# A change to a kernel

A Trainium2 kernel in Tile. Each change is traced through the code before it is run; then its result is given, and at the end why.

## The inputs

From the reference program:

~~~python
D_MODEL = 1024
BATCH = 1
SEQ = 1024
DEPTH = 2
DEC_BATCH = 1
DEC_SEQ = 32
PAST_LEN = 128
CHUNK = 64
N_A = DEPTH // 2
N_B = DEPTH - N_A
D_MIX = D_MODEL
CONV_W = 3
N_HEADS = 16
HEAD_DIM = D_MODEL // N_HEADS
D_ATT = N_HEADS * HEAD_DIM
D_FF = 2816
Q_BLOCK = 128
EPS = 1e-6
kernel_name = "yoco_shortconv_fox_convffn_step"
_drawn_inputs = setup_inputs
def setup_inputs(seed: int = 0) -> dict:
    key = jax.random.key(seed)
    ks = jax.random.split(key, 24)
    f32 = jnp.float32
    nrm = lambda k, shape, s: jax.random.normal(k, shape, f32) * s
    gain = lambda k, shape: 1.0 + 0.01 * jax.random.normal(k, shape, f32)
    w_kv = nrm(ks[9], (D_MODEL, 2 * D_ATT + N_HEADS), D_MODEL ** -0.5)
    w_kv = w_kv.at[:, 2 * D_ATT:].multiply(0.1)
    return {
        "x_prompt": nrm(ks[0], (BATCH, SEQ, D_MODEL), 1.0),
        "x_sample": nrm(ks[1], (DEC_BATCH, DEC_SEQ, D_MODEL), 1.0),
        "state_conv_a": nrm(ks[2], (N_A, DEC_BATCH, CONV_W - 1, D_MIX), 1.0),
        "state_ffn_conv": nrm(ks[3], (DEPTH, DEC_BATCH, CONV_W - 1, 2 * D_FF), 1.0),
        "cache_k": nrm(ks[4], (DEC_BATCH, PAST_LEN, N_HEADS, HEAD_DIM), 1.0),
        "cache_v": nrm(ks[5], (DEC_BATCH, PAST_LEN, N_HEADS, HEAD_DIM), 1.0),
        "cache_logf": jax.nn.log_sigmoid(4.0 + 0.1 * jax.random.normal(ks[6], (DEC_BATCH, PAST_LEN, N_HEADS), f32)),
        "a_norm": gain(ks[7], (N_A, D_MODEL)),
        "w_a_in": nrm(ks[8], (N_A, D_MODEL, 3 * D_MIX), D_MODEL ** -0.5),
        "a_conv_w": nrm(ks[10], (N_A, CONV_W, D_MIX), CONV_W ** -0.5),
        "w_a_out": nrm(ks[11], (N_A, D_MIX, D_MODEL), D_MIX ** -0.5),
        "kv_norm": gain(ks[12], (D_MODEL,)),
        "w_kv": w_kv,
        "b_f": 4.0 + 0.1 * jax.random.normal(ks[13], (N_HEADS,), f32),
        "b_norm": gain(ks[14], (N_B, D_MODEL)),
        "w_q": nrm(ks[15], (N_B, D_MODEL, D_ATT), D_MODEL ** -0.5),
        "w_o": nrm(ks[16], (N_B, D_ATT, D_MODEL), D_ATT ** -0.5),
        "ffn_norm": gain(ks[17], (DEPTH, D_MODEL)),
        "w_ffn_up": nrm(ks[18], (DEPTH, D_MODEL, 2 * D_FF), D_MODEL ** -0.5),
        "ffn_conv_w": nrm(ks[19], (DEPTH, CONV_W, 2 * D_FF), CONV_W ** -0.5),
        "w_ffn_down": nrm(ks[20], (DEPTH, D_FF, D_MODEL), D_FF ** -0.5),
        "final_norm": gain(ks[21], (D_MODEL,)),
    }
def setup_inputs(seed=0):
    import zlib
    import numpy as np
    out = dict(_drawn_inputs(seed))
    spreads = {}
    factors = {'cache_logf': 200.0,
     'a_norm': 3.829,
     'kv_norm': 157.76,
     'b_norm': 200.0,
     'ffn_norm': 26.765,
     'final_norm': 163.425,
     'cache_k': 29.063,
     'cache_v': 37.474}
    for name, (base, spread) in spreads.items():
        noise = np.random.default_rng([zlib.crc32(name.encode()), seed]).standard_normal(out[name].shape)
        drawn = base * np.exp(spread * noise) if base else spread * noise
        out[name] = __import__('jax').numpy.asarray(drawn.astype(out[name].dtype))
    for name, factor in factors.items():
        out[name] = (out[name] * factor).astype(out[name].dtype)
    return out
~~~

## The kernel

This version passes the check below. Parts that the changes do not touch are left out, as marked.

~~~python
from contextlib import ExitStack, contextmanager
from itertools import zip_longest
import numpy as np
import concourse.bass as bass
import concourse.bacc as bacc
import concourse.tile as tile
from concourse import mybir
from concourse.bass_utils import run_bass_kernel_spmd
from concourse.masks import make_identity
F32 = mybir.dt.float32
BF = mybir.dt.bfloat16
F32R = mybir.dt.float32r
AF = mybir.ActivationFunctionType
OP = mybir.AluOpType
D = 1024
SEQ = 1024
DEC = 32
PAST = 128
HEADS = 16
HD = 64
DFF = 2816
EPS = 1e-6
TT = SEQ + DEC
S0 = SEQ
PAD = 2
TC = TT + PAD
CA = ((0, 384), (384, 768), (768, TT))
LO, HI = slice(0, 64), slice(64, 128)
HALF = ((LO, HI), (HI, LO))
CH = ((0, 352), (352, 704), (704, TT))
ENDS = tuple((i, i + TT // 4) for i in range(0, TT, TT // 4))
NK = D // 128
NF = DFF // 128
NP = HEADS // 2
SLOTS = 17
NEG = -3.0e38
ORDER = (0, 2, 1, 3)
BANKS = dict(d=(3, 512), s=(2, 1024), o=(1, 512))
WIDE = ''.join(t * n for t, (n, _) in BANKS.items())
AHEAD = 30
MATMULS = 6
def spread(c, before, less=0):
    cut = [(max(c[0], a), min(c[1], b), i) for i, (a, b) in enumerate(((0, SEQ), (SEQ, TT)), 1)]
    if not before:
        return [(slice(*c), slice(*c))]
    return [(slice(a, b), slice(a + i * before - less, b + i * before - less)) for a, b, i in cut if a < b]
class Net:
    def __init__(self, ctx, tc, a):
        self.tc, self.nc, self.a = tc, tc.nc, a
        self.xp = ctx.enter_context(tc.tile_pool(name="xp", bufs=3 * NK))
        self.np_ = ctx.enter_context(tc.tile_pool(name="np", bufs=1))
        self.wp = ctx.enter_context(tc.tile_pool(name="wp", bufs=2))
        self.cp = ctx.enter_context(tc.tile_pool(name="cp", bufs=1))
        self.sm = ctx.enter_context(tc.tile_pool(name="sm", bufs=2))
        self.ps = ctx.enter_context(tc.tile_pool(name="ps", bufs=1, space=bass.MemoryType.PSUM))
        self.dr = ctx.enter_context(tc.tile_pool(name="dr", bufs=1, space=bass.MemoryType.DRAM))
        self.wide = True
        self.turn = 0
        self.xd = self.dr.tile([NK, 128, TT], F32, name="xd")
        self.last = []
        self.ready = []
    def keep(self, name, shape=None, dt=F32):
        return self.xp.tile(shape or [128, TT], dt, name=name, tag="x")
    def slot(self, name, shape=None, dt=F32, tag="slot", bufs=None):
        return self.ph.tile(shape or [128, TT], dt, name=name, tag=tag, **({"bufs": bufs} if bufs else {}))
    def temp(self, name):
        return self.slot(name, None, F32, *self.temps)
    @contextmanager
    def phase(self, bufs, temps=("slot", None)):
        self.temps = temps
        with self.tc.tile_pool(name="ph", bufs=bufs) as self.ph:
            yield
    def bank(self, tag):
        n, w = BANKS[tag]
        return self.ps.tile([128, w], F32, name="pb_" + tag, tag=tag, bufs=n)
    def dbank(self):
        if not self.wide:
            return self.bank("d")
        tag = WIDE[self.turn % len(WIDE)]
        self.turn += 1
        return self.bank(tag)
    def const(self, name, src, shape):
        t = self.cp.tile(shape, F32, name=name)
        self.nc.sync.dma_start(t, src)
        return t
    def consts(self):
        nc, a = self.nc, self.a
        self.gain = self.const("gain", a["gains"], [128, 6, NK])
        self.kq = self.cp.tile([128, 2, NK], F32, name="kq")
        nc.vector.tensor_copy(self.kq[:, 0], self.gain[:, 2])
        nc.vector.tensor_scalar(self.kq[:, 1], self.gain[:, 3], HD ** -0.5, None, op0=OP.mult)
        self.ident = self.cp.tile([128, 128], F32, name="ident")
        make_identity(nc, self.ident)
        self.ones = self.cp.tile([128, 128], F32, name="ones")
        nc.vector.memset(self.ones, 1.0)
        self.epst = self.cp.tile([128, 1], F32, name="epst")
        nc.vector.memset(self.epst, EPS)
    def weights(self, src, gain=None, keep=False, cuts=((0, 8),)):
        nc = self.nc
        raw = self.wp.tile([128, NK, 128], F32, name="wraw", bufs=1)
        src = src.rearrange("p (k c) -> p k c", c=128)
        for i, j in cuts:
            nc.sync.dma_start(raw[:, i:j], src[:, i:j])
        if gain is not None:
            n = 128 // len(gain)
            for i, g in enumerate(gain):
                cs = slice(i * n, (i + 1) * n)
                nc.gpsimd.tensor_mul(raw[:, :, cs], raw[:, :, cs], g[:, :, None].to_broadcast([128, NK, n]))
        h, l = (self.keep(n, [128, NK, 128], F32R) if keep else self.wp.tile([128, NK, 128], F32R, name=n)
                for n in ("wh", "wl"))
        for i, j in cuts:
            nc.scalar.activation(h[:, i:j], raw[:, i:j], AF.Copy)
            nc.vector.tensor_sub(l[:, i:j], raw[:, i:j], h[:, i:j].bitcast(F32))
        return h, l
    def split(self, src, name, gain=None, keep=True, cuts=((slice(0, TT), slice(0, TT)),)):
        nc = self.nc
        h, l = ((self.keep if keep else self.slot)(name + i, dt=F32R) for i in "hl")
        for d, p in cuts:
            if gain is None:
                self.high = nc.scalar.activation(h[:, d], src[:, p], AF.Copy)
                nc.vector.tensor_sub(l[:, d], src[:, p], h[:, d].bitcast(F32))
            else:
                self.high = nc.scalar.activation(h[:, d], src[:, p], AF.Copy, scale=gain)
                nc.vector.scalar_tensor_tensor(l[:, d], src[:, p], gain, h[:, d].bitcast(F32),
                                               op0=OP.mult, op1=OP.subtract)
        return h, l
    def chain(self, ps, w, xs, c, ks=None):
        nc = self.nc
        n = len(xs)
        for i in ks or range(n):
            (xh, xl), (wh, wl) = xs[i], w[i]
            nc.tensor.matmul(ps, wh, xh[:, c[0]:c[1]], start=(i == 0), stop=False)
            nc.tensor.matmul(ps, wh, xl[:, c[0]:c[1]], start=False, stop=False)
            nc.tensor.matmul(ps, wl, xh[:, c[0]:c[1]], start=False, stop=(i == n - 1))
    def start(self, acc, fresh):
        self.acc, self.fresh, self.raws, self.rs = acc, fresh, [], None
    def outer(self, w, xs, cuts):
        ps = [self.dbank()[:, :c[1] - c[0]] for c in cuts]
        for k in range(NK):
            for t, c in zip(ps, cuts):
                self.chain(t, w, xs, c, range(k, k + 1))
        return ps
    def unit(self, src, xs, dst, before=0):
        nc = self.nc
        h, l = self.ready.pop(0) if self.ready else self.weights(src)
        w = [(h[:, k], l[:, k]) for k in range(NK)]
        if self.fresh:
            for t, c in zip(self.outer(w, xs, CH), CH):
                for p, d in spread(c, before):
                    nc.scalar.activation(dst[:, d], t[:, p.start - c[0]:p.stop - c[0]], AF.Copy)
            self.raws.append((dst, before))
            self.fresh -= 1
            if not self.fresh:
                self.settle()
            return
        for c in CH:
            ps = self.dbank()[:, :c[1] - c[0]]
            self.chain(ps, w, xs, c)
            for p, d in spread(c, before):
                nc.vector.tensor_mul(dst[:, d], ps[:, p.start - c[0]:p.stop - c[0]], self.rs[:, p])
    def settle(self):
        for r, c in self.rstd(self.acc):
            for t, before in self.raws:
                for p, d in spread(c, before):
                    self.nc.vector.tensor_mul(t[:, d], t[:, d], r[:, p.start - c[0]:p.stop - c[0]])
    def square_add(self, x, acc, m, hurry=False):
        nc = self.nc
        n = x.shape[-1]
        if m == 0:
            nc.scalar.activation(acc, x, AF.Square)
        else:
            sq = self.temp("sq")[:, :n]
            nc.scalar.activation(sq, x, AF.Square)
            (nc.vector if hurry or m == NK - 1 else nc.gpsimd).tensor_add(acc, acc, sq)
    def rstd(self, acc, cuts=CH):
        nc = self.nc
        out = self.rs = self.np_.tile([128, TT], F32, name="rstd")
        w, e = self.temp("half"), self.temp("step")
        for c in cuts:
            cs = slice(*c)
            ps = self.dbank()[:, :c[1] - c[0]]
            nc.tensor.matmul(ps, self.ones, acc[:, cs], start=True, stop=True)
            nc.scalar.activation(e[:, cs], ps, AF.Sqrt, bias=self.epst, scale=1.0 / D)
            nc.vector.tensor_scalar(w[:, cs], ps, -0.5 / D, -0.5 * EPS, op0=OP.mult, op1=OP.add)
            nc.vector.reciprocal(out[:, cs], e[:, cs])
            nc.vector.tensor_mul(e[:, cs], out[:, cs], out[:, cs])
            nc.vector.tensor_mul(e[:, cs], e[:, cs], w[:, cs])
            nc.vector.scalar_tensor_tensor(out[:, cs], e[:, cs], 1.5, out[:, cs], op0=OP.add, op1=OP.mult)
            yield out[:, cs], c
    def finish(self, units, acts, x):
        nc, g = self.nc, len(acts)
        ws = [self.weights(u, keep=True) for u in units]
        acc = self.np_.tile([128, TT], F32, name="acc")
        norm = self.rstd(acc, ENDS)
        for c in ENDS:
            cs, n = slice(*c), c[1] - c[0]
            self.turn = WIDE.index("o")
            for m in range(NK):
                w = [tuple(t[:, i % 8] for t in ws[i // 8]) for i in range(m * g, m * g + g)]
                ps = self.bank("ds"[m % 2])[:, :n]
                self.chain(ps, w, acts, c)
                nc.vector.tensor_add(x[m][:, cs], x[m][:, cs], ps)
                self.square_add(x[m][:, cs], acc[:, cs], m, True)
            r, _ = next(norm)
            per = 2
            for m in range(0, NK, per):
                y = self.keep("y", [128, per, n])
                for i in range(per):
                    gain = self.gain[:, 5, m + i:m + i + 1]
                    if c is ENDS[-1] and m + per < NK:
                        nc.vector.scalar_tensor_tensor(y[:, i], x[m + i][:, cs], gain, r, op0=OP.mult, op1=OP.mult)
                    else:
                        nc.scalar.activation(y[:, i], x[m + i][:, cs], AF.Copy, scale=gain)
                        nc.gpsimd.tensor_mul(y[:, i], y[:, i], r)
                nc.sync.dma_start(self.a["o_y"][m:m + per, :, cs].rearrange("m p c -> p m c"), y)
    def halo(self, u, st):
        v = bass.AP(tensor=u.tensor, offset=u.offset, ap=[u.ap[0], [SEQ + PAD, 2], [1, PAD]])
        self.nc.gpsimd.tensor_copy(v, st.rearrange("p (a b) -> p a b", b=2))
    def tail(self, dst, u):
        v = bass.AP(tensor=u.tensor, offset=u.offset + SEQ, ap=[u.ap[0], [PAD + DEC, 2], [1, PAD]])
        self.nc.gpsimd.tensor_copy(dst.rearrange("p (a b) -> p a b", b=2), v)
    def conv(self, u, w):
        nc = self.nc
        y = self.slot("y", [128, TC])
        nc.scalar.activation(y, u[:, 0:TC], AF.Copy, scale=w[:, 0:1])
        nc.vector.scalar_tensor_tensor(y, u[:, 1:1 + TC], w[:, 1:2], y, op0=OP.mult, op1=OP.add)
        nc.vector.scalar_tensor_tensor(y, u[:, 2:2 + TC], w[:, 2:3], y, op0=OP.mult, op1=OP.add)
        return y
    def down(self, units, acts, x, done=None):
        for _ in self.down_steps(units, acts, x, done):
            pass
    def down_steps(self, units, acts, x, done=None):
        nc = self.nc
        g = len(acts)
        tiles = {}
        def wt(i):
            if i // 8 not in tiles:
                tiles[i // 8] = self.weights(units[i // 8])
            h, l = tiles[i // 8]
            return h[:, i % 8], l[:, i % 8]
        for m in range(NK):
            w = [wt(m * g + k) for k in range(g)]
            for c in CH:
                ps = self.dbank()
                self.chain(ps[:, :c[1] - c[0]], w, acts, c)
                nc.vector.tensor_add(x[m][:, c[0]:c[1]], x[m][:, c[0]:c[1]], ps[:, :c[1] - c[0]])
                yield
            if done:
                done(m)
    def normed(self, x, name, gain, first=False):
        acc = self.np_.tile([128, TT], F32, name="acc")
        parts = {}
        def f(m):
            parts[m] = self.split(x[m], name, None if gain is None else self.gain[:, gain, m:m + 1],
                                  cuts=[(slice(*c),) * 2 for c in (CH if first and m == 0 else ((0, TT),))])
            with self.tc.issue_after(self.high.ins):
                self.square_add(x[m], acc, m)
        return f, acc, parts
    def pipeline(self, n, group, make, down, done):
        acts, pend = [], None
        first = n % group
        groups = [list(range(first))] if first else []
        groups += [list(range(i, i + group)) for i in range(first, n, group)]
        for gi, g in enumerate(groups):
            mine = []
            for j, i in enumerate(g):
                mine.append(make(i))
                if j == 0 and pend and not (gi == len(groups) - 1):
                    down(*pend, None)
                    pend = None
            if pend:
                down(*pend, None)
            pend = (gi, mine)
        down(*pend, done)
    def convs(self, state, taps, n):
        t = self.slot("cv", [128, 11, n])
        st, cw, out = (t[:, i:j].rearrange("p i n -> p (i n)").rearrange("p (n i) -> p n i", n=n)
                       for i, j in ((0, 4), (4, 7), (7, 11)))
        self.nc.sync.dma_start(st, state)
        self.nc.sync.dma_start(cw, taps)
        return st, cw, out
    def mixer(self, x, parts, done):
        a, nc = self.a, self.nc
        xs = [parts[k] for k in range(NK)]
        st, cw, out = self.convs(a["st_a"], a["cw_a"], NK)
        def make(t):
            gc = self.slot("gc")
            self.unit(a["w_in"][NK + t], xs, gc)
            u = self.slot("u", [128, TC + PAD])
            self.unit(a["w_in"][2 * NK + t], xs, u, PAD)
            for p, d in spread((0, TT), PAD):
                nc.vector.tensor_mul(u[:, d], u[:, d], gc[:, p])
            self.halo(u, st[:, t])
            self.tail(out[:, t], u)
            y = self.conv(u, cw[:, t])
            gb = self.slot("gb")
            self.unit(a["w_in"][t], xs, gb)
            for p, d in spread((0, TT), PAD, PAD):
                nc.vector.tensor_mul(y[:, d], y[:, d], gb[:, p])
            return self.split(y, "act", keep=False, cuts=spread((0, TT), PAD, PAD))
        def down(gi, acts, done):
            self.down(a["w_out"][4 * gi:4 * gi + 4], acts, x, done)
        self.pipeline(NK, 4, make, down, done)
        nc.sync.dma_start(a["o_conv_a"], out)
    def ffn(self, l, x, parts, done):
        a, nc = self.a, self.nc
        xs = [parts[k] for k in range(NK)]
        st, cw, out = self.convs(a["st_f"][l], a["cw_f"][l], 2 * NF)
        def up(t):
            u = self.slot("u", [128, TC + PAD])
            self.unit(a["w_up"][l, t], xs, u, PAD)
            return u
        def convolved(u, t):
            self.halo(u, st[:, t])
            self.tail(out[:, t], u)
            return self.conv(u, cw[:, t])
        def make(t):
            g = up(t)
            v = up(NF + t) if self.fresh else None
            g = convolved(g, t)
            nc.scalar.activation(g, g, AF.Silu)
            v = convolved(v or up(NF + t), NF + t)
            nc.vector.tensor_mul(v, v, g)
            return self.split(v, "act", keep=False, cuts=spread((0, TT), PAD, PAD))
        def down(gi, acts, done):
            u = gi * 4 - 2 if gi else 0
            (self.down if done or gi < NF // 4 else self.finish)(a["w_down"][l, u:u + len(acts)], acts, x,
                                                                 *([done] if done else []))
        self.pipeline(NF, 4, make, down, done)
        nc.sync.dma_start(a["o_conv_f"][l], out)
    def masks(self):
        nc = self.nc
        jp = self.keep("jp", [128, 128], mybir.dt.int32)
        nc.gpsimd.iota(jp, pattern=[[1, 128]], base=0, channel_multiplier=-1)
        self.mask = self.slot("mask", [128, SEQ], BF, "mask", 1)
        nc.vector.memset(self.mask, 0.0)
        nc.vector.tensor_scalar(self.mask[:, SEQ - 128:], jp, 0.0, NEG, op0=OP.is_gt, op1=OP.mult)
    def forget(self, xs):
        nc, a = self.nc, self.a
        H, nb, ls = HEADS, NK + 2, TT - SEQ
        raw = self.keep("wfr", [128, NK, H])
        nc.sync.dma_start(raw, a["w_f"])
        nc.vector.tensor_mul(raw, raw, self.gain[:, 2, :, None].to_broadcast([128, NK, H]))
        w = self.keep("wf", [128, NK, 48], F32R)
        nc.vector.memset(w.bitcast(F32), 0.0)
        nc.scalar.activation(w[:, :, 0:H], raw, AF.Copy)
        nc.vector.tensor_sub(w[:, :, 32:32 + H], raw, w[:, :, 0:H].bitcast(F32))
        bf = self.const("bf", a["b_f"], [128, H])
        tri = self.keep("tri", [128, 128])
        nc.vector.tensor_scalar(tri, self.mask[:, SEQ - 128:], 0.0, None, op0=OP.is_lt)
        nc.vector.tensor_add(tri, tri, self.ident)
        f, u, v, d, e, lf, base, c = (self.keep("f" + n, [128, nb, H]) for n in "zuvdelbc")
        nc.vector.memset(f, 0.0)
        z = self.keep("z", [H, TT])
        low = self.keep("zl", [H, TT])
        for t in CH:
            n = t[1] - t[0]
            ps = self.bank("s")
# ... lines 359 to 365 left out
        ps = self.bank("s")[:, :nb * H].rearrange("p (b h) -> p b h", h=H)
# ... lines 367 to 392 left out
        for _ in range(3):
# ... lines 394 to 416 left out
        for src, dst, old in ((ek, self.kb, self.cb), (eq, self.qb, None)):
# ... lines 418 to 432 left out
    def scratch(self):
        self.kb, self.qb, self.cb, self.oh, self.ol = (
            self.dr.tile(shape, F32, name=n) for n, shape in (
                ("kbd", [HEADS, 4, TT]), ("qbd", [HEADS, 4, TT]), ("cbd", [HEADS, 4, PAST]),
                ("ohd", [NP, 128, TT]), ("old", [NP, 128, TT])))
    def put(self, dst, src):
        nc = self.nc
        hi = dst.rearrange("p b (x c) -> p b x c", c=64)[:, :, 0:4:3]
        lo = dst.rearrange("p b (x c) -> p b x c", c=64)[:, :, 1:3]
        v = src.rearrange("p b (x c) -> p b x c", c=64)
        nc.scalar.activation(hi, v, AF.Copy)
        nc.vector.tensor_sub(lo, v, hi.bitcast(F32))
    def stacks(self, h):
        def new(name):
            return self.slot(name, None, F32R, "stk", 4) if h % 3 == 2 else self.keep(name, dt=F32R)
        return {"h": h, **{n: new(n) for n in ("ka", "kb", "qa", "qb")}}
    def fill(self, s, t, c):
        nc, cs, h = self.nc, slice(*c), s["h"]
        self.last.append(nc.sync.dma_start(self.a["o_k"][h // 2][HALF[h % 2][0], cs], t[LO]))
        nc.scalar.activation(s["ka"][LO, cs], t[LO], AF.Copy)
        nc.scalar.activation(s["qa"][HI, cs], t[HI], AF.Copy)
        nc.vector.tensor_sub(s["ka"][HI, cs], t[LO], s["ka"][LO, cs].bitcast(F32))
        nc.vector.tensor_sub(s["qa"][LO, cs], t[HI], s["qa"][HI, cs].bitcast(F32))
        nc.scalar.activation(s["kb"][LO, cs], t[LO], AF.Copy)
        nc.scalar.activation(s["qb"][LO, cs], t[HI], AF.Copy)
    def rows(self, s):
        for n, src in (("kb", self.kb), ("qb", self.qb)):
            self.nc.sync.dma_start(s[n][64:68].bitcast(F32), src[s["h"]])
    def values(self, p, vp, v, c):
        nc = self.nc
        cs = slice(*c)
        nc.sync.dma_start(self.a["o_v"][p][:, cs], v)
        ps = self.bank("d")
# ... lines 466 to 488 left out
    def soften(self, blocks, rows):
        nc = self.nc
        nb = len(blocks)
        st = self.sm.tile([128, 6], F32, name="st", bufs=6)
        for i, (ps, m, prob) in enumerate(blocks):
# ... lines 494 to 496 left out
        for i, (ps, m, prob) in enumerate(blocks):
# ... lines 498 to 500 left out
        for i, (ps, m, prob) in enumerate(blocks):
# ... lines 502 to 504 left out
        blocks = []
# ... lines 506 to 528 left out
        def av(b, pt, n):
            for kt in (2 * b, 2 * b + 1):
                off = (kt - 2 * b) * 256
                m = min(256, n - off)
                for h in range(2):
                    nc.tensor.matmul(ob[:, 256 - m:], vt[:, kt], pt[:, h * 512 + off:h * 512 + off + m],
                                     start=(kt == 0 and h == 0), stop=(kt == 2 * j + 1 and h == 1),
                                     skip_group_check=True)
# ... lines 537 to 556 left out
    def join(self, h, ob, starts, n, direct=None):
        nc = self.nc
        own, other = HALF[h % 2]
        t = self.slot("ot", [128, 512], F32, "ot", 2)
        m = n * len(starts)
        nc.scalar.activation(t[own, :m], ob[other, :m], AF.Copy)
        nc.vector.tensor_add(t[own, :m], ob[own, :m], t[own, :m])
        if direct:
            for k, c in enumerate(starts):
                ks = slice(k * n, (k + 1) * n)
                oh, ol = (d[own, c:c + n] for d in direct)
                nc.scalar.activation(oh, t[own, ks], AF.Copy)
                nc.vector.tensor_sub(ol, t[own, ks], oh.bitcast(F32))
            return
        hi = self.slot("oh", [128, 512], F32R, "oh", 1)
        nc.scalar.activation(hi[own, :m], t[own, :m], AF.Copy)
        nc.vector.tensor_sub(t[own, :m], t[own, :m], hi[own, :m].bitcast(F32))
        for k, c in enumerate(starts):
            ks = slice(k * n, (k + 1) * n)
            nc.sync.dma_start(self.oh[h // 2][own, c:c + n], hi[own, ks].bitcast(F32))
            nc.sync.dma_start(self.ol[h // 2][own, c:c + n], t[own, ks])
# ... lines 578 to 581 left out
        blocks = []
# ... lines 583 to 591 left out
        ps = self.bank("d")
# ... lines 593 to 628 left out
        self.acts = [self.gather(NP - 2), self.gather(NP - 1, [b * 256 for b in ORDER[:2]])]
        for cost in self.mix(*pend, self.acts[-1]):
            yield HEADS - 1, cost
    def gather(self, p, starts=None):
        nc = self.nc
        acts = [self.keep("act", dt=F32R) for _ in "hl"]
        for t, src in zip(acts, (self.oh, self.ol)):
            t = t.bitcast(F32)
            if starts is None:
                nc.sync.dma_start(t, src[p])
                continue
            nc.sync.dma_start(t[0:64], src[p][0:64])
            for cs in [slice(c, c + 256) for c in starts] + [slice(SEQ, TT)]:
                nc.sync.dma_start(t[64:128, cs], src[p][64:128, cs])
        return acts
    def weave(self, main, total, fillers):
        head, at, n = None, 0.0, 0
# ... lines 646 to 660 left out
    def attention(self, x, parts, done):
        nc, a = self.nc, self.a
        xs = [parts[k] for k in range(NK)]
        self.scratch()
        self.masks()
        self.wide = False
        self.heads, self.vs = [], {}
        forget = self.forget(xs)
        def dense(src, gain, put):
            h, l = self.weights(src, gain)
            w = [(h[:, t], l[:, t]) for t in range(NK)]
# ... lines 672 to 682 left out
            for c in CA:
                d, n = self.dbank()[:, :c[1] - c[0]], c[1] - c[0]
                for k in range(NK):
                    self.chain(d, w, xs, c, range(k, k + 1))
                    if k % 2 and k + 1 < NK:
                        yield
                t = self.slot("stage", [128, 384], F32, "stage", 3)
                nc.vector.tensor_mul(t[:, :n], d, self.rs[:, c[0]:c[1]])
                put(t[:, :n], c)
                yield
        def keys(h):
            s = self.stacks(h)
            self.heads.append(s)
            s["v"] = self.vs[h // 2]
            yield from dense(a["w_kq"][h], (self.kq[:, 0], self.kq[:, 1]), lambda t, c: self.fill(s, t, c))
        def values(p):
            vp = self.vs[p] = self.slot("vp", [128, NK + 1, 256], F32R, "vp", 2)
            yield from dense(a["w_v"][p], (self.gain[:, 2],), lambda t, c: self.values(p, vp, t, c))
        def outs(ps, first, done=None):
            if done:
                acts = self.acts
            else:
                with self.tc.issue_after(self.last[-3].ins):
                    acts = [self.gather(p) for p in ps]
            if first == 0:
                for m in range(NK):
                    x[m] = self.keep(f"x{m}")
                    with self.tc.issue_after(self.last[-1].ins):
                        nc.sync.dma_start(x[m], self.xd[m])
            yield from self.down_steps(a["w_o"][first:first + len(ps)], acts, x, done)
        def mixed(h, vals):
            other = keys(h)
            for i, _ in enumerate(other):
                yield
                if i % 2 and vals:
                    next(vals, None)
                    yield
            self.rows(self.heads[h])
        half = {}
        def fillers(h):
            if h == HEADS - 1:
                def last():
                    yield from outs(range(0, 4), 0)
                    yield from outs(range(4, 6), 4)
                return 6 * NK, last()
            p = h // 2 + 1
            if p < NP and h % 2 == 0:
                half[p] = values(p)
                next(half[p], None)
            v = half.get(p)
            return 18 if v else 12, mixed(h + 1, v)
        def first():
            yield from values(0)
            yield from keys(0)
        for _ in zip_longest(first(), forget):
            pass
        self.rows(self.heads[0])
        self.weave(self.attend(), 13.0, fillers)
        self.wide = True
        for _ in outs(range(6, 8), 6, done):
            pass
def build(ctx, tc, a):
    net = Net(ctx, tc, a)
    nc = net.nc
    net.consts()
    x = [net.keep(f"x{m}") for m in range(NK)]
    for m in range(NK):
        for c in CH if m == 0 else ((0, TT),):
            nc.sync.dma_start(x[m][:, c[0]:c[1]], a["x"][m][:, c[0]:c[1]])
            if m == 0 and c == CH[0]:
                net.ready.append(net.weights(a["w_in"][NK], cuts=((0, 2), (2, 8))))
        if m == 1:
            net.ready.append(net.weights(a["w_in"][2 * NK]))
    with net.phase(SLOTS):
        f, acc, parts = net.normed(x, "x", 0, True)
        for m in range(NK):
            f(m)
        net.start(acc, 2)
        f, acc, nparts = net.normed(x, "x", 1)
        net.mixer(x, parts, f)
        net.start(acc, 2)
        parts = nparts
        f, acc, nparts = net.normed(x, "x", None)
        def spill(m):
            f(m)
            nc.sync.dma_start(net.xd[m], x[m])
        net.ffn(0, x, parts, spill)
        net.start(acc, 1)
        parts = nparts
    with net.phase(1, ("stk", 4)):
        f, acc, nparts = net.normed(x, "x", 4)
        net.attention(x, parts, f)
        net.start(acc, 2)
        parts = nparts
    with net.phase(SLOTS):
        net.ffn(1, x, parts, None)
def cols(v):
    v = np.asarray(v)
    n = v.shape[-1] // 128
    return np.ascontiguousarray(np.moveaxis(v.reshape(v.shape[:-1] + (n, 128)), -1, 0))
def up_units(w):
    w = np.asarray(w)
    m = w.shape[1] // 128
    return np.ascontiguousarray(w.reshape(w.shape[0] // 128, 128, m, 128).transpose(2, 1, 0, 3)).reshape(m, 128, -1)
def down_units(w, sizes=(4, 4)):
    w = np.asarray(w)
    k = w.shape[0] // 128
    t = w.reshape(k, 128, w.shape[1] // 128, 128)
    out = []
    edges = np.cumsum((0,) + sizes)
    for i, j in zip(edges, edges[1:]):
        b = t[i:j].transpose(2, 0, 1, 3).reshape(-1, 128, 128)
        out.append(b.reshape(-1, 8, 128, 128).transpose(0, 2, 1, 3).reshape(-1, 128, 1024))
    return np.ascontiguousarray(np.concatenate(out))
def state(s):
    s = cols(s)
    return np.ascontiguousarray(np.concatenate([np.zeros_like(s), s], axis=1).transpose(0, 2, 1))
def lay(i):
    i = {k: np.asarray(v) for k, v in i.items()}
    x = np.concatenate([i["x_prompt"][0].T, i["x_sample"][0].T], axis=1)
    wkv, wq = i["w_kv"], i["w_q"][0]
    gains = np.stack([i["a_norm"][0], i["ffn_norm"][0], i["kv_norm"], i["b_norm"][0], i["ffn_norm"][1], i["final_norm"]])
    return {
        "x": np.ascontiguousarray(x).reshape(NK, 128, TT),
        "gains": cols(gains),
        "w_in": up_units(i["w_a_in"][0]),
        "w_out": down_units(i["w_a_out"][0]),
        "st_a": state(i["state_conv_a"][0, 0]),
        "cw_a": np.ascontiguousarray(cols(i["a_conv_w"][0]).transpose(0, 2, 1)),
        "w_up": np.stack([up_units(w) for w in i["w_ffn_up"]]),
        "w_down": np.stack([down_units(w, (2, 4, 4, 4, 4, 4)) for w in i["w_ffn_down"]]),
        "st_f": np.stack([state(s) for s in i["state_ffn_conv"][:, 0]]),
        "cw_f": np.stack([np.ascontiguousarray(cols(w).transpose(0, 2, 1)) for w in i["ffn_conv_w"]]),
        "w_v": up_units(wkv[:, D:2 * D]),
        "w_kq": up_units(np.stack([wkv[:, :D].reshape(D, HEADS, HD), wq.reshape(D, HEADS, HD)], axis=2).reshape(D, 2 * D)),
        "w_f": np.ascontiguousarray(wkv[:, 2 * D:].reshape(NK, 128, HEADS).transpose(1, 0, 2)),
        "b_f": np.ascontiguousarray(np.broadcast_to(i["b_f"], (128, HEADS))),
        "w_o": down_units(i["w_o"][0], (4, 2, 2)),
        "c_k": np.ascontiguousarray(i["cache_k"][0].transpose(1, 2, 0)).reshape(NP, 128, PAST),
        "c_v": np.ascontiguousarray(i["cache_v"][0].reshape(PAST, NP, 128).transpose(1, 0, 2)),
        "c_f": np.ascontiguousarray(i["cache_logf"][0]),
    }
OUTS = {
    "o_y": (NK, 128, TT), "o_k": (NP, 128, TT), "o_v": (NP, 128, TT), "o_f": (SEQ + DEC, HEADS),
    "o_conv_a": (128, NK, 4), "o_conv_f": (2, 128, 2 * NF, 4),
}
def kernel(**inputs):
    ins = lay(inputs)
    nc = bacc.Bacc("TRN2", target_bir_lowering=False, num_devices=1)
    arrays, args = {}, {}
    for n, v in ins.items():
        arrays[f"in_{n}"] = v
        args[n] = nc.dram_tensor(f"in_{n}", v.shape, mybir.dt.from_np(v.dtype), kind="ExternalInput").ap()
    for n, shape in OUTS.items():
        args[n] = nc.dram_tensor(f"out_{n}", shape, F32, kind="ExternalOutput").ap()
    with tile.TileContext(nc, schedule_with_timeline_sim=True) as tc, ExitStack() as ctx:
        build(ctx, tc, args)
    got = run_bass_kernel_spmd(nc, [arrays], core_ids=[0]).results[0]
# ... lines 841 to 843 left out
    def tokens(v):
        t = v.reshape(-1, TT).T
        return c(t[:SEQ]), c(t[S0:])
# ... lines 847 to 858 left out
~~~

## The check

Each version is built for the chip and then run in the instruction-level simulator with its race detector on. The run must end, and the outputs must be finite and agree with the reference within bounds. A version can fail by a data race, a semaphore race, a deadlock, NaN or inf, wrong values, a read of memory that it has not written, or a refusal by the build. The simulator fills memory that was never written with NaN and refuses most reads of bytes that still belong to an earlier tile. Tile gives a tile its slot at its first write; tiles of one tag take their slots in the order in which the code first writes them, while other ready work may be reordered; a deadlock over slots is found when the kernel is built.

## Change 1, to the kernel above

~~~diff
--- before.py
+++ after.py
@@ -28,14 +28,19 @@
 LO, HI = slice(0, 64), slice(64, 128)
 HALF = ((LO, HI), (HI, LO))
 CH = ((0, 352), (352, 704), (704, TT))
+HB = TT // 2
+QB = HB // 2
+WID = TT + 2 * PAD
 ENDS = tuple((i, i + TT // 4) for i in range(0, TT, TT // 4))
 NK = D // 128
 NF = DFF // 128
 NP = HEADS // 2
-SLOTS = 17
+SLOTS = 20
+UPSLOTS = 14
 NEG = -3.0e38
 ORDER = (0, 2, 1, 3)
 BANKS = dict(d=(3, 512), s=(2, 1024), o=(1, 512))
+UPBANKS = dict(d=(2, 512), p=(3, 1024))
 WIDE = ''.join(t * n for t, (n, _) in BANKS.items())
 AHEAD = 30
 MATMULS = 6
@@ -48,15 +53,14 @@
     def __init__(self, ctx, tc, a):
         self.tc, self.nc, self.a = tc, tc.nc, a
         self.xp = ctx.enter_context(tc.tile_pool(name="xp", bufs=3 * NK))
-        self.np_ = ctx.enter_context(tc.tile_pool(name="np", bufs=1))
-        self.wp = ctx.enter_context(tc.tile_pool(name="wp", bufs=2))
+        self.wp = ctx.enter_context(tc.tile_pool(name="wp", bufs=4))
         self.cp = ctx.enter_context(tc.tile_pool(name="cp", bufs=1))
         self.sm = ctx.enter_context(tc.tile_pool(name="sm", bufs=2))
-        self.ps = ctx.enter_context(tc.tile_pool(name="ps", bufs=1, space=bass.MemoryType.PSUM))
         self.dr = ctx.enter_context(tc.tile_pool(name="dr", bufs=1, space=bass.MemoryType.DRAM))
         self.wide = True
         self.turn = 0
-        self.xd = self.dr.tile([NK, 128, TT], F32, name="xd")
+        self.xd = [[self.dr.tile([128, c[1] - c[0]], F32, name=f"xd{m}{i}") for i, c in enumerate(CH)]
+                   for m in range(NK)]
         self.last = []
         self.ready = []
     def keep(self, name, shape=None, dt=F32):
@@ -66,15 +70,25 @@
     def temp(self, name):
         return self.slot(name, None, F32, *self.temps)
     @contextmanager
-    def phase(self, bufs, temps=("slot", None)):
-        self.temps = temps
-        with self.tc.tile_pool(name="ph", bufs=bufs) as self.ph:
+    def phase(self, bufs, temps=("slot", None), banks=BANKS):
+        self.temps, self.banks, self.rtag = temps, banks, ("slot", None) if temps[0] == "slot" else ("rs", 1)
+        with (self.tc.tile_pool(name="ph", bufs=bufs) as self.ph,
+              self.tc.tile_pool(name="ps", bufs=1, space=bass.MemoryType.PSUM) as self.ps):
             yield
+    def spilled(self, m):
+        return zip(self.xd[m], (slice(*c) for c in CH))
+    def spill(self, x, m):
+        for d, cs in self.spilled(m):
+            self.nc.sync.dma_start(d, x[m][:, cs])
+    def load(self, x, m):
+        x[m] = self.keep(f"x{m}")
+        for d, cs in self.spilled(m):
+            self.nc.sync.dma_start(x[m][:, cs], d)
     def bank(self, tag):
-        n, w = BANKS[tag]
+        n, w = self.banks[tag]
         return self.ps.tile([128, w], F32, name="pb_" + tag, tag=tag, bufs=n)
     def dbank(self):
-        if not self.wide:
+        if not self.wide or self.banks is UPBANKS:
             return self.bank("d")
         tag = WIDE[self.turn % len(WIDE)]
         self.turn += 1
@@ -106,7 +120,7 @@
             for i, g in enumerate(gain):
                 cs = slice(i * n, (i + 1) * n)
                 nc.gpsimd.tensor_mul(raw[:, :, cs], raw[:, :, cs], g[:, :, None].to_broadcast([128, NK, n]))
-        h, l = (self.keep(n, [128, NK, 128], F32R) if keep else self.wp.tile([128, NK, 128], F32R, name=n)
+        h, l = (self.keep(n, [128, NK, 128], F32R) if keep else self.wp.tile([128, NK, 128], F32R, name=n, tag="w")
                 for n in ("wh", "wl"))
         for i, j in cuts:
             nc.scalar.activation(h[:, i:j], raw[:, i:j], AF.Copy)
@@ -174,7 +188,7 @@
             (nc.vector if hurry or m == NK - 1 else nc.gpsimd).tensor_add(acc, acc, sq)
     def rstd(self, acc, cuts=CH):
         nc = self.nc
-        out = self.rs = self.np_.tile([128, TT], F32, name="rstd")
+        out = self.rs = self.slot("rstd", None, F32, *self.rtag)
         w, e = self.temp("half"), self.temp("step")
         for c in cuts:
             cs = slice(*c)
@@ -190,14 +204,13 @@
     def finish(self, units, acts, x):
         nc, g = self.nc, len(acts)
         ws = [self.weights(u, keep=True) for u in units]
-        acc = self.np_.tile([128, TT], F32, name="acc")
+        acc = self.keep("acc")
         norm = self.rstd(acc, ENDS)
         for c in ENDS:
             cs, n = slice(*c), c[1] - c[0]
-            self.turn = WIDE.index("o")
             for m in range(NK):
                 w = [tuple(t[:, i % 8] for t in ws[i // 8]) for i in range(m * g, m * g + g)]
-                ps = self.bank("ds"[m % 2])[:, :n]
+                ps = self.bank("dp"[m % 2])[:, :n]
                 self.chain(ps, w, acts, c)
                 nc.vector.tensor_add(x[m][:, cs], x[m][:, cs], ps)
                 self.square_add(x[m][:, cs], acc[:, cs], m, True)
@@ -248,7 +261,7 @@
             if done:
                 done(m)
     def normed(self, x, name, gain, first=False):
-        acc = self.np_.tile([128, TT], F32, name="acc")
+        acc = (self.slot if first else self.keep)("acc")
         parts = {}
         def f(m):
             parts[m] = self.split(x[m], name, None if gain is None else self.gain[:, gain, m:m + 1],
@@ -256,6 +269,51 @@
             with self.tc.issue_after(self.high.ins):
                 self.square_add(x[m], acc, m)
         return f, acc, parts
+    def summed(self, x):
+        acc = self.keep("acc")
+        def f(m):
+            self.square_add(x[m], acc, m)
+            self.spill(x, m)
+        return f, acc
+    def blocks(self, x, acc, gain):
+        nc = self.nc
+        first, second = slice(0, HB), slice(HB, TT)
+        k2 = NK // 2
+        norm = self.rstd(acc, ENDS)
+        b = {n: [None] * k2 for n in ("11", "21", "22", "t1", "t2", "t3", "t4")}
+        def room(near=True):
+            return (self.keep if near else self.slot)("b", [128, 2, HB], F32R)
+        def scaled(m, cs):
+            nc.vector.scalar_tensor_tensor(x[m][:, cs], x[m][:, cs], self.gain[:, gain, m:m + 1], self.rs[:, cs],
+                                           op0=OP.mult, op1=OP.mult)
+        def parts(src, t=None):
+            t = t or room()
+            nc.scalar.activation(t[:, 0], src, AF.Copy)
+            nc.vector.tensor_sub(t[:, 1], src, t[:, 0].bitcast(F32))
+            return t
+        next(norm), next(norm)
+        for m in range(NK):
+            scaled(m, first)
+            b["21" if m >= k2 else "11"][m % k2] = parts(x[m][:, first])
+        for _ in norm:
+            pass
+        for m in range(NK):
+            scaled(m, second)
+            if m >= k2:
+                b["22"][m - k2] = parts(x[m][:, second])
+        for k in range(k2):
+            b11, b12 = x[k][:, first], x[k][:, second]
+            b21, b22 = x[k + k2][:, first], x[k + k2][:, second]
+            t = {n: room(k == 0 or n in ("t1", "t2")) for n in ("t1", "t2", "t3", "t4")}
+            f = [self.slot("f", [128, 2, HB]) for _ in range(2)]
+            f = {"t1": f[0][:, 0], "t2": f[0][:, 1], "t3": f[1][:, 0], "t4": f[1][:, 1]}
+            nc.vector.tensor_sub(f["t1"], b12, b11)
+            nc.gpsimd.tensor_sub(f["t2"], b22, f["t1"])
+            nc.vector.tensor_sub(f["t3"], b22, b12)
+            nc.gpsimd.tensor_sub(f["t4"], f["t2"], b21)
+            for n in t:
+                b[n][k] = parts(f[n], t[n])
+        return b
     def pipeline(self, n, group, make, down, done):
         acts, pend = [], None
         first = n % group
@@ -273,7 +331,7 @@
             pend = (gi, mine)
         down(*pend, done)
     def convs(self, state, taps, n):
-        t = self.slot("cv", [128, 11, n])
+        t = self.slot("cv", [128, 11, n], F32, "cv", 1)
         st, cw, out = (t[:, i:j].rearrange("p i n -> p (i n)").rearrange("p (n i) -> p n i", n=n)
                        for i, j in ((0, 4), (4, 7), (7, 11)))
         self.nc.sync.dma_start(st, state)
@@ -302,32 +360,117 @@
             self.down(a["w_out"][4 * gi:4 * gi + 4], acts, x, done)
         self.pipeline(NK, 4, make, down, done)
         nc.sync.dma_start(a["o_conv_a"], out)
-    def ffn(self, l, x, parts, done):
+    def block(self, src, i):
+        t = self.slot("wr", [128, NK // 2, 128], F32, "wr", 5)
+        self.nc.sync.dma_start(t, src.rearrange("p (k c) -> p k c", c=128)[:, i * 4:i * 4 + 4])
+        return t
+    def operand(self, src):
+        nc = self.nc
+        t = self.wp.tile([128, 2, NK // 2, 128], F32R, name="wb", tag="w")
+        nc.scalar.activation(t[:, 0], src, AF.Copy)
+        nc.vector.tensor_sub(t[:, 1], src, t[:, 0].bitcast(F32))
+        return t
+    def product(self, ps, w, b, begin=True, end=True):
+        nc = self.nc
+        for q in range(2):
+            cs = slice(q * QB, (q + 1) * QB)
+            for k, t in enumerate(b):
+                for n, (i, j) in enumerate(((0, 0), (0, 1), (1, 0))):
+                    nc.tensor.matmul(ps[:, q, :QB], w[:, i, k], t[:, j, cs], start=(begin and k == 0 and n == 0),
+                                     stop=(end and k == len(b) - 1 and n == 2), skip_group_check=True)
+    def pair(self, top, low, b):
+        nc = self.nc
+        u, v = (self.slot("u", [128, WID]) for _ in "uv")
+        mid = self.slot("mid", [128, HB], F32, "mid", 2)
+        a11, a21, a22, a12 = self.block(top, 0), self.block(low, 0), self.block(low, 1), self.block(top, 1)
+        s1, s2, s3 = (self.slot("ws", [128, NK // 2, 128], F32, "ws", 3) for _ in range(3))
+        p1 = self.operand(a11)
+        nc.gpsimd.tensor_add(s1, a21, a22)
+        nc.gpsimd.tensor_sub(s2, s1, a11)
+        p6 = self.operand(s2)
+        p2 = self.operand(a12)
+        nc.gpsimd.tensor_sub(s3, a11, a21)
+        p7 = self.operand(s3)
+        p5 = self.operand(s1)
+        p4 = self.operand(a22)
+        nc.gpsimd.tensor_sub(s2, a12, s2)
+        p3 = self.operand(s2)
+        def bank():
+            t = self.bank("p").rearrange("p (q c) -> p q c", q=2)
+            return t, t[:, :, :QB]
+        def two(t):
+            return t.rearrange("p (q c) -> p q c", q=2)
+        c11, u3 = two(u[:, PAD:PAD + HB]), two(v[:, PAD:PAD + HB])
+        m = two(mid)
+        ps, p = bank()
+        self.product(ps, p1, b["11"])
+        nc.scalar.activation(c11, p, AF.Copy)
+        qs, q = bank()
+        self.product(qs, p6, b["t2"])
+        nc.vector.tensor_add(m, c11, q)
+        self.product(ps, p2, b["21"], begin=False)
+        nc.scalar.activation(c11, p, AF.Copy)
+        qs, q = bank()
+        self.product(qs, p7, b["t3"])
+        nc.vector.tensor_add(u3, m, q)
+        rs, r = bank()
+        self.product(rs, p5, b["t1"])
+        self.late(v, u3, r)
+        qs, q = bank()
+        self.product(qs, p4, b["t4"])
+        nc.vector.tensor_sub(u3, u3, q)
+        self.product(rs, p3, b["22"], begin=False)
+        self.late(u, m, r)
+        return u, v
+    def late(self, dst, src, ps):
+        a = HB + PAD
+        self.nc.vector.tensor_add(dst[:, a:a + QB], src[:, 0], ps[:, 0])
+        n = SEQ - HB - QB
+        self.nc.vector.tensor_add(dst[:, a + QB:a + QB + n], src[:, 1, :n], ps[:, 1, :n])
+        self.nc.vector.tensor_add(dst[:, WID - DEC:], src[:, 1, n:], ps[:, 1, n:])
+    def ffn(self, l, x, acc, gain, done):
         a, nc = self.a, self.nc
-        xs = [parts[k] for k in range(NK)]
+        b = self.blocks(x, acc, gain)
         st, cw, out = self.convs(a["st_f"][l], a["cw_f"][l], 2 * NF)
-        def up(t):
-            u = self.slot("u", [128, TC + PAD])
-            self.unit(a["w_up"][l, t], xs, u, PAD)
-            return u
         def convolved(u, t):
             self.halo(u, st[:, t])
             self.tail(out[:, t], u)
             return self.conv(u, cw[:, t])
         def make(t):
-            g = up(t)
-            v = up(NF + t) if self.fresh else None
+            g, v = self.pair(a["w_up"][l, t], a["w_up"][l, NF + t], b)
             g = convolved(g, t)
             nc.scalar.activation(g, g, AF.Silu)
-            v = convolved(v or up(NF + t), NF + t)
+            v = convolved(v, NF + t)
             nc.vector.tensor_mul(v, v, g)
-            return self.split(v, "act", keep=False, cuts=spread((0, TT), PAD, PAD))
+            h = (self.slot if t % 2 else self.keep)("acth", dt=F32R)
+            low = self.slot("actl", dt=F32R)
+            for d, p in spread((0, TT), PAD, PAD):
+                nc.scalar.activation(h[:, d], v[:, p], AF.Copy)
+                nc.vector.tensor_sub(low[:, d], v[:, p], h[:, d].bitcast(F32))
+            return h, low
         def down(gi, acts, done):
-            u = gi * 4 - 2 if gi else 0
-            (self.down if done or gi < NF // 4 else self.finish)(a["w_down"][l, u:u + len(acts)], acts, x,
-                                                                 *([done] if done else []))
-        self.pipeline(NF, 4, make, down, done)
+            units = a["w_down"][l, 2 * gi:2 * gi + 2]
+            if gi < NF // 2 - 1:
+                return self.stream(units, acts)
+            for m in range(NK):
+                self.load(x, m)
+            (self.down if done else self.finish)(units, acts, x, *([done] if done else []))
+        self.pipeline(NF, 2, make, down, done)
         nc.sync.dma_start(a["o_conv_f"][l], out)
+    def stream(self, units, acts):
+        nc, g = self.nc, len(acts)
+        tiles = []
+        for m in range(NK):
+            if m * g % 8 == 0:
+                tiles.append(self.weights(units[m * g // 8]))
+            w = [tuple(t[:, i % 8] for t in tiles[i // 8]) for i in range(m * g, m * g + g)]
+            for c, d in zip(CH, self.xd[m]):
+                t = self.slot("xs", [128, c[1] - c[0]], F32, "xs", 5)
+                nc.sync.dma_start(t, d)
+                ps = self.bank("d")[:, :c[1] - c[0]]
+                self.chain(ps, w, acts, c)
+                nc.vector.tensor_add(t, t, ps)
+                nc.sync.dma_start(d, t)
     def masks(self):
         nc = self.nc
         jp = self.keep("jp", [128, 128], mybir.dt.int32)
@@ -706,9 +849,8 @@
                     acts = [self.gather(p) for p in ps]
             if first == 0:
                 for m in range(NK):
-                    x[m] = self.keep(f"x{m}")
                     with self.tc.issue_after(self.last[-1].ins):
-                        nc.sync.dma_start(x[m], self.xd[m])
+                        self.load(x, m)
             yield from self.down_steps(a["w_o"][first:first + len(ps)], acts, x, done)
         def mixed(h, vals):
             other = keys(h)
@@ -758,24 +900,22 @@
         for m in range(NK):
             f(m)
         net.start(acc, 2)
-        f, acc, nparts = net.normed(x, "x", 1)
+        f, acc = net.summed(x)
         net.mixer(x, parts, f)
-        net.start(acc, 2)
-        parts = nparts
-        f, acc, nparts = net.normed(x, "x", None)
-        def spill(m):
+    with net.phase(UPSLOTS, banks=UPBANKS):
+        net.start(acc, 0)
+        f, nacc, parts = net.normed(x, "x", None)
+        def put_away(m):
             f(m)
-            nc.sync.dma_start(net.xd[m], x[m])
-        net.ffn(0, x, parts, spill)
-        net.start(acc, 1)
-        parts = nparts
+            net.spill(x, m)
+        net.ffn(0, x, acc, 1, put_away)
     with net.phase(1, ("stk", 4)):
-        f, acc, nparts = net.normed(x, "x", 4)
+        net.start(nacc, 1)
+        f, acc = net.summed(x)
         net.attention(x, parts, f)
-        net.start(acc, 2)
-        parts = nparts
-    with net.phase(SLOTS):
-        net.ffn(1, x, parts, None)
+    with net.phase(UPSLOTS, banks=UPBANKS):
+        net.start(acc, 0)
+        net.ffn(1, x, acc, 4, None)
 def cols(v):
     v = np.asarray(v)
     n = v.shape[-1] // 128
@@ -810,7 +950,7 @@
         "st_a": state(i["state_conv_a"][0, 0]),
         "cw_a": np.ascontiguousarray(cols(i["a_conv_w"][0]).transpose(0, 2, 1)),
         "w_up": np.stack([up_units(w) for w in i["w_ffn_up"]]),
-        "w_down": np.stack([down_units(w, (2, 4, 4, 4, 4, 4)) for w in i["w_ffn_down"]]),
+        "w_down": np.stack([down_units(w, (2,) * (NF // 2)) for w in i["w_ffn_down"]]),
         "st_f": np.stack([state(s) for s in i["state_ffn_conv"][:, 0]]),
         "cw_f": np.stack([np.ascontiguousarray(cols(w).transpose(0, 2, 1)) for w in i["ffn_conv_w"]]),
         "w_v": up_units(wkv[:, D:2 * D]),
~~~

### Trace

1. Hunks in order.
 - Constants: `HB`=528, `QB`=264, `WID`=1060; `SLOTS` 20, `UPSLOTS` 14; `UPBANKS` d 2x512, p 3x1024.
 - `__init__`: pool `np` goes, `wp` gets 4 buffers, `xd` becomes 24 DRAM tiles.
 - `phase`: opens its own PSUM pool, sets `rtag`. `spill`/`load` are new; `bank`/`dbank` use `self.banks`.
 - `weights`: wh and wl share tag "w".
 - `rstd`, `finish`, `normed`: acc and rstd move to "x", "slot" or "rs"; `finish` uses banks d and p.
 - `summed`, `blocks`: new; operand quadrants of x in tags "x" and "slot".
 - `convs`: tag "cv".
 - `ffn`, with `block`, `operand`, `product`, `pair`, `late`, `stream`: seven-product multiplication, residual accumulated in DRAM.
 - `attention`, `build`, `lay`: `load`, new order, `w_down` cut in groups of two.

2. Is the algebra right? Weights: a11 and a12 are the k halves of `top`, a21 and a22 those of `low`. s1=a21+a22, s2=s1-a11, s3=a11-a21, then `tensor_sub(s2, a12, s2)` gives a12-s2. Data: t1=b12-b11, t2=b22-t1, t3=b22-b12, t4=t2-b21. Products: P1=a11·b11, P6=s2·t2, P2=a12·b21, P7=s3·t3, P5=s1·t1, P4=a22·t4, P3=(a12-s2)·b22. The code forms m=P1+P6, c11=P1+P2, u3=m+P7, v late=u3+P5, u3-P4, u late=m+P5+P3. Those are C11, C22, C21 and C12 of the Winograd form. `late(v, u3, r)` precedes the in-place subtraction from u3, and Tile orders that read before the overwrite.

3. Layout of u. The first half fills columns 2..529. `late`: a=530, 530..793 from q=0; n=1024-528-264=232 fills 794..1025; `dst[:, WID - DEC:]` is 1028..1059 from the remaining 32. `halo` writes 0-1 and 1026-1027. All 1060 columns have a writer before `conv`, and `tail` reads 1024-1025 and 1058-1059.

4. PSUM. d takes 2 banks and p 3x2, eight in all. `ps[:, q, :QB]` puts q=0 and q=1 at columns 0 and 512, one bank each, 264 columns. `product(ps, p2, ..., begin=False)` adds after ScalarE has read P1. Are the bits still set? The Trainium skill's PSUM page says the stop flag has no effect and that a synchronised read within a group is allowed; no other `start` touches that tile between. P5 then P3 is the same pattern. Each vector instruction takes one PSUM operand.

5. p slots per pair: ps A, qs B, qs C, rs B, then qs likely A. rs needs only m=P1+P6 done with the first qs, issued earlier; the second copy out of ps frees A. The next pair's ps takes C after u3=m+P7. No wait points forward.

6. Tag "w", 4 buffers: first writes p1,p6,p2,p7,p5,p4,p3 follow the product order, so the oldest frees first. `stream` allocates wh, wl twice; its chains need only pending acts and d banks. "ws" has 3: s1 frees at p5, s3 at p7, s2 at p3. "wr" has 5 for four blocks. No cycle appears.

7. Tag "x", 24 slots. Phase 2 starts with 8 x and acc. `blocks` adds 8 (b11, b21) for 17, then 4 b22 for 21; acc frees after `rstd`, leaving 20; k=0 takes four for 24. k=1 needs two: x[0] and x[4] end with k=0, so two free. k=2 and k=3 repeat this. At the end 22 remain and 2 are free. `acth` uses one per even t: t=0, t=2; t=4 needs t=0 back, and `stream` for group 0 is emitted after make(2). This closes.

8. The last group: eight x loads follow all makes, so the 22 quadrants drain. With `put_away`, does 8 x + 16 parts + acc + acth = 26 lock? x[m] ends at its split, square and spill, so each m adds only one net slot: 12 at m=0, and about 18 by m=7. `finish`: 8 x, 4 weight tiles, acc, acth = 14, leaving 10 for y.

9. Tag "slot", 14 in the up phase. t3 and t4 for k=1..3 hold 6. Last group: pend 3, mine 1, then u,v,y or v,h,l: 7 within the 8 left. Phase 1: pend 8, mine 6, y,h,l 3, rs 1 = 18 of 20. The old 17 with cv needs 18 at that point; the pending down can run early and free acts, so the old count is not a contradiction.

10. Phase 3: nacc now holds an "x" slot beside 16 parts until `rstd` reads it, which needs only acc, PSUM, "stk" and "rs". Part of `dense` and `forget` is left out; the printed `zip_longest(first(), forget)` starts values first, and nothing printed makes `rstd` wait on `forget`.

11. Space in the up phase, bytes per partition with 32-byte padding: xp 24x4224=101376; wp 4x4096+4096=20480; cp 192+64+512+512+32+64=1376; slot 14x4256=59584; wr 10240; mid 4224; ws 6144; xs 5x1408=7040; cv 1952. Sum 212416. The SBUF page's usable space is about 208 KiB, here taken as about 212,800, leaving about 400. `st` takes 6x32=192, leaving about 200. Any other `sm` or `cp` tile would be in left-out lines, so this is tight and not fully decidable. Phase 1: 123232+20x4256+352=208704, looser.

12. DRAM residual. `summed` spills x[m] after its last addition; `scaled` overwrites x only later, and Tile tracks that read. `stream` loads `xd[m][i]`, adds, stores; the next group's load depends on that DRAM tile. The DMA page says one queue does not order such transfers, but these are tracked tile accesses, so a semaphore stands between them. `load` fetches the sum before the last down.

13. Weight units: (2,)*11 gives 16 blocks, two units per group; `units = a["w_down"][l, 2 * gi:2 * gi + 2]`, index m*2+k; `stream` appends at m=0 and m=4. Matches.

14. `blocks` norm: two `next` calls cover 0..527 of quarters of 264, exactly `first`; the rest precede `second`. `net.start(acc, 0)` clears rs before `rstd` sets it. GpSimd's new operands are all SBUF fp32.

15. Accuracy: sums and differences are formed in fp32 and then split in two float32r parts, so every product keeps three terms. Winograd enlarges rounding by a small factor, and the large b_norm and kv_norm gains sharpen attention. Some risk of wrong values remains, without a line that decides it.

16. Weighing: no certain fault was found. The riskiest new access is the reaccumulation into ps after a read, closed by the set bits and `begin=False`. The residual risks are the margin of about 200 bytes and rounding. The version is expected to pass.

Verdict before the run: it passes the check (chance of passing: 73 in 100).

### Result

The version passed the check.

## Why change 1 passed

A near version deadlocked:

~~~text
DeadlockException: Deadlock detected!
Tile wraw_504 (needed by I-505, InstDMACopy from kernel.py::117) is waiting for a slot of tag 'wraw' (without tag= or offset=, a tile's tag is its name) of pool 'wp' (bufs=1); all of that tag's slots are held by wraw_411.
Tile xl_199 (needed by I-201, InstTensorScalarPtr from kernel.py::138) is waiting for a slot of tag 'x' of pool 'xp' (bufs=24); all of that tag's slots are held by acc_146, x0_107, x1_108, x2_109, x3_110, x4_111, x5_112, x6_113, x7_114, xh_147, xh_156, xh_163, xh_170, xh_177, xh_184, xh_191, xh_198, xl_148, xl_157, xl_164, xl_171, xl_178, xl_185, xl_192.
[cut]
~~~

From that version to this one:

~~~diff
--- before.py
+++ after.py
@@ -37,5 +37,5 @@
 NP = HEADS // 2
 SLOTS = 20
-UPSLOTS = 12
+UPSLOTS = 14
 NEG = -3.0e38
 ORDER = (0, 2, 1, 3)
@@ -262,5 +262,5 @@
                 done(m)
     def normed(self, x, name, gain, first=False):
-        acc = self.keep("acc")
+        acc = (self.slot if first else self.keep)("acc")
         parts = {}
         def f(m):
@@ -282,8 +282,6 @@
         norm = self.rstd(acc, ENDS)
         b = {n: [None] * k2 for n in ("11", "21", "22", "t1", "t2", "t3", "t4")}
-        near = [2 * k2 + 14]
-        def room():
-            near[0] -= 1
-            return (self.keep if near[0] >= 0 else self.slot)("b", [128, 2, HB], F32R)
+        def room(near=True):
+            return (self.keep if near else self.slot)("b", [128, 2, HB], F32R)
         def scaled(m, cs):
             nc.vector.scalar_tensor_tensor(x[m][:, cs], x[m][:, cs], self.gain[:, gain, m:m + 1], self.rs[:, cs],
@@ -307,6 +305,7 @@
             b11, b12 = x[k][:, first], x[k][:, second]
             b21, b22 = x[k + k2][:, first], x[k + k2][:, second]
-            t = {n: room() for n in ("t1", "t2", "t3", "t4")}
-            f = {n: v[:, 1].bitcast(F32) for n, v in t.items()}
+            t = {n: room(k == 0 or n in ("t1", "t2")) for n in ("t1", "t2", "t3", "t4")}
+            f = [self.slot("f", [128, 2, HB]) for _ in range(2)]
+            f = {"t1": f[0][:, 0], "t2": f[0][:, 1], "t3": f[1][:, 0], "t4": f[1][:, 1]}
             nc.vector.tensor_sub(f["t1"], b12, b11)
             nc.gpsimd.tensor_sub(f["t2"], b22, f["t1"])
@@ -333,5 +332,5 @@
         down(*pend, done)
     def convs(self, state, taps, n):
-        t = self.slot("cv", [128, 11, n])
+        t = self.slot("cv", [128, 11, n], F32, "cv", 1)
         st, cw, out = (t[:, i:j].rearrange("p i n -> p (i n)").rearrange("p (n i) -> p n i", n=n)
                        for i, j in ((0, 4), (4, 7), (7, 11)))
@@ -467,5 +466,5 @@
             w = [tuple(t[:, i % 8] for t in tiles[i // 8]) for i in range(m * g, m * g + g)]
             for c, d in zip(CH, self.xd[m]):
-                t = self.slot("xs", [128, c[1] - c[0]], F32, "xs", 6)
+                t = self.slot("xs", [128, c[1] - c[0]], F32, "xs", 5)
                 nc.sync.dma_start(t, d)
                 ps = self.bank("d")[:, :c[1] - c[0]]
~~~

The tight place is tag `x` in the first phase. `build` keeps eight `x{m}` tiles, and `down` still has to add into them. `split` then keeps xh and xl for all eight blocks, 16 more. That is 24, exactly `bufs=3 * NK`.

The removed pool `np_` used to hold `acc` outside this tag. `acc = (self.slot if first else self.keep)("acc")` now puts the first one under tag `slot`, so the count stays at 24.

The near version had `acc = self.keep("acc")`. Its message lists `acc_146`, `x0_107` to `x7_114`, eight xh and seven xl, which is 24, while `xl_199` waits as the 25th.

Nothing frees one. The x tiles and parts wait for units that need the last xl. `acc` is released only after `rstd` reads it, and by the code order `settle` takes its `d` banks after the two fresh units have taken all six banks of `WIDE`, with chains that need `xl_199`. That last link is likely, since the message is cut; the `wraw` wait is likely a consequence.

The rule of shared slots per tag comes from the message and the stated slot rule. In the later phase `acc` may stay in `x`, because `put_away` spills each x[m] and lets it go.

On a chip. No chip run of this version is shown, and a pass in the simulator leaves that open.

The trace in hindsight. The forecast was right. The trace counted tag `x` in the up phases (steps 7 and 8), but step 7 opens with "Phase 2 starts with 8 x and acc" and nowhere counts tag `x` in the first phase, 8 + 16 = 24 of 24, where the real risk lay. Step 9 counts only `slot` there, and step 1 only names the move of `acc`. Step 10 rested on left-out lines. The result settles the open doubts of steps 11, 15 and 16 for this check: the space fits, and the values stay within bounds.

To carry over. When a tile moves from its own pool into a shared tag, count that tag's live tiles at every call site, the first phase included; here 8 + 16 already filled all 24 slots before `acc`.
